# A change to a kernel

A Trainium2 kernel in raw Bass. Each change is traced through the code before it is run; then its result is given, and at the end why.

## The inputs

From the reference program:

~~~python
D_MODEL = 2048
BATCH = 1
SEQ = 256
DEPTH = 1
DEC_BATCH = 8
DEC_SEQ = 1
PAST_LEN = 2048
PAGE_SIZE = 128
D_MIX = D_MODEL
D_HGRN = D_MIX // 2
HGRN_DK = 128
HGRN_DV = 128
HGRN_HEADS = D_HGRN // HGRN_DV
D_FORGET = HGRN_HEADS * HGRN_DK
D_POOL = D_MIX - D_HGRN
POOL_WINDOWS = (2, 4, 8, 16)
N_POOL = len(POOL_WINDOWS)
D_PG = D_POOL // N_POOL
POOL_BUF = max(POOL_WINDOWS) - 1
D_IN = 2 * D_FORGET + 2 * D_HGRN + D_POOL
D_FF = -(-(8 * D_MODEL) // (3 * 256)) * 256
PLE_DIM = 256
CHUNK = 16
EPS = 1e-6
kernel_name = "hymba_hgrn2_multiscale_pool_decoder"
_drawn_inputs = setup_inputs
def setup_inputs(seed: int = 0) -> dict:
    key = jax.random.key(seed)
    ks = jax.random.split(key, 20)
    f32 = jnp.float32
    def nrm(k, shape, scale):
        return jax.random.normal(k, shape, f32) * scale
    def gain(k, shape):
        return 1.0 + 0.02 * jax.random.normal(k, shape, f32)
    return {
        'x_prompt': nrm(ks[0], (BATCH, SEQ, D_MODEL), 1.0),
        'x_sample': nrm(ks[1], (DEC_BATCH, DEC_SEQ, D_MODEL), 1.0),
        'state_hgrn': nrm(ks[2], (DEPTH, DEC_BATCH, HGRN_HEADS, HGRN_DK, HGRN_DV), 0.5),
        'state_pool': nrm(ks[3], (DEPTH, DEC_BATCH, POOL_BUF, D_POOL), 1.0),
        'p_prompt': nrm(ks[4], (DEPTH, BATCH, SEQ, PLE_DIM), 1.0),
        'p_sample': nrm(ks[5], (DEPTH, DEC_BATCH, DEC_SEQ, PLE_DIM), 1.0),
        'g_mix': gain(ks[6], (DEPTH, D_MODEL)),
        'w_in': nrm(ks[7], (DEPTH, D_MODEL, D_IN), D_MODEL ** -0.5),
        'lb_logits': nrm(ks[8], (DEPTH, D_FORGET), 0.5),
        'g_head': gain(ks[9], (DEPTH, HGRN_DV)),
        'w_pool': nrm(ks[10], (DEPTH, N_POOL, D_PG, D_PG), D_PG ** -0.5),
        'pool_scale': gain(ks[11], (DEPTH, D_POOL)),
        'w_out': nrm(ks[12], (DEPTH, D_MIX, D_MODEL), D_MIX ** -0.5),
        'g_ffn': gain(ks[13], (DEPTH, D_MODEL)),
        'w_gate_up': nrm(ks[14], (DEPTH, D_MODEL, 2 * D_FF), D_MODEL ** -0.5),
        'w_down': nrm(ks[15], (DEPTH, D_FF, D_MODEL), D_FF ** -0.5),
        'w_ple': nrm(ks[16], (DEPTH, PLE_DIM, D_MODEL), PLE_DIM ** -0.5),
        'g_ple': gain(ks[17], (DEPTH, D_MODEL)),
        'w_ple_gate': nrm(ks[18], (DEPTH, D_MODEL, D_MODEL), D_MODEL ** -0.5),
        'g_final': gain(ks[19], (D_MODEL,)),
    }
def setup_inputs(seed=0):
    import zlib
    import numpy as np
    out = dict(_drawn_inputs(seed))
    spreads = {}
    factors = {'g_head': 7.106, 'pool_scale': 5.444, 'g_ffn': 4.746, 'g_ple': 7.438, 'g_final': 2.91}
    for name, (base, spread) in spreads.items():
        noise = np.random.default_rng([zlib.crc32(name.encode()), seed]).standard_normal(out[name].shape)
        drawn = base * np.exp(spread * noise) if base else spread * noise
        out[name] = __import__('jax').numpy.asarray(drawn.astype(out[name].dtype))
    for name, factor in factors.items():
        out[name] = (out[name] * factor).astype(out[name].dtype)
    return out
~~~

## The kernel

This version passes the check below. Parts that the changes do not touch are left out, as marked.

~~~python
from contextlib import ExitStack
import numpy as np
import concourse.bass as bass
from concourse import mybir
ALU = mybir.AluOpType
ACT = mybir.ActivationFunctionType
F32 = mybir.dt.float32
F16 = mybir.dt.float16
U8 = mybir.dt.uint8
P = 128
D = 2048
KT = D // P
SEQ = 256
NSAMP = 8
TOK = SEQ + NSAMP
HEADS = 8
DK = 128
PAIRS = HEADS // 2
WINDOWS = (2, 4, 8, 16)
POOL_BUF = max(WINDOWS) - 1
PLE = 256
DFF = 5632
FT = DFF // P
EPS = 1e-6
LEVELS = 8
COLS = 512
BLOCK_KT = 2
TPG = COLS // P
RAW_SLOTS = 4
HL_SLOTS = 8
AHEAD = 4
WSCALE = 1024.0
NSCALE = 8.0
# ... lines 34 to 41 left out
VEC_AT = {}
for _name, _n in VEC_ROWS:
    VEC_AT[_name] = (sum(n for _, n in VEC_ROWS[:len(VEC_AT)]), _n)
NVEC = sum(n for _, n in VEC_ROWS)
class Stage:
    def __init__(self, prev, groups, bpg, closed=False, vstep=None, after_pad=False, dmas=1):
        self.dmas = dmas
        self.groups, self.bpg, self.closed, self.after_pad = groups, bpg, closed, after_pad
# ... lines 50 to 58 left out
        self.t_end = self.t0 + TPG * closings
# ... lines 60 to 84 left out
S_IN = Stage(None, 10, 8)
S_POOL = Stage(S_IN, 1, 2, closed=True)
S_OUT = Stage(S_POOL, 4, 8)
S_PLE = Stage(S_OUT, 1, 4, closed=True)
S_FFN = Stage(S_PLE, DFF // 256, 8, dmas=2)
S_DOWN = Stage(S_FFN, 4, FT // BLOCK_KT, vstep=24)
S_GATE = Stage(S_DOWN, 4, 8, after_pad=True)
# ... lines 92 to 121 left out
def drain_of(name):
    return JOBS[JOB[name]][1], drained_value(JOB[name])
def build(nc, io):
    with ExitStack() as ctx:
        def sb(name, shape, dt=F32):
            return ctx.enter_context(nc.sbuf_tensor(name, shape, dt))
        def sem(name):
            return ctx.enter_context(nc.semaphore(name))
# ... lines 130 to 137 left out
        n_hi = nrm[:, 0:KT * TOK // 2].bitcast(F16).rearrange("p (k t) -> p k t", t=TOK)
        n_lo = nrm[:, KT * TOK // 2:].bitcast(F16).rearrange("p (k t) -> p k t", t=TOK)
        m_hi = mix[:, 0:KT * TOK // 2].bitcast(F16).rearrange("p (k t) -> p k t", t=TOK)
        m_lo = mix[:, KT * TOK // 2:].bitcast(F16).rearrange("p (k t) -> p k t", t=TOK)
        x_tok = xe[:, 0:2 * D].rearrange("p (a d) -> p a d", a=2)
        x_smp = xe[0:NSAMP, 2 * D:3 * D]
        e_all = xe[:, 0:KT * TOK].rearrange("p (k t) -> p k t", t=TOK)
# ... lines 145 to 148 left out
        pd_all = u_all
# ... lines 150 to 152 left out
        xn_tok = big[:, 0:2 * D].rearrange("p (a d) -> p a d", a=2)
        xn_smp = big[0:NSAMP, 2 * D:3 * D]
        ple_tok = big[:, 3 * D:3 * D + 2 * PLE].rearrange("p (a d) -> p a d", a=2)
        ple_smp = big[0:NSAMP, 3 * D + 2 * PLE:3 * D + 3 * PLE]
        vec_rows = big[0:NVEC, 3 * D + 3 * PLE:3 * D + 3 * PLE + P]
        junk = big[:, 4 * D:5 * D]
# ... lines 159 to 162 left out
        pd_hi = nrm[:, 0:HEADS * TOK // 2].bitcast(F16).rearrange("p (k t) -> p k t", t=TOK)
        pd_lo = nrm[:, HEADS * TOK // 2:HEADS * TOK].bitcast(F16).rearrange("p (k t) -> p k t", t=TOK)
# ... lines 165 to 180 left out
        o_tok = sb("o_tok", [P, HEADS, 2, P])
        gate_t = sb("gate_t", [P, TPG, TOK])
        a32 = sb("a32", [P, 2, TOK])
        tg32 = sb("tg32", [P, 2, TOK])
        ident = sb("ident", [P, P])
        ones = sb("ones", [P, P])
# ... lines 187 to 191 left out
        vec = sb("vec", [P, NVEC])
        gm8 = sb("gm8", [P, KT])
        gf8 = sb("gf8", [P, KT])
        gh8 = sb("gh8", [P, 1])
        ps8 = sb("ps8", [P, 8])
        lbt = sb("lbt", [P, 4, 8])
        nomlb = sb("nomlb", [P, 8])
        ss = sb("ss", [P, 3])
        rs = sb("rs", [P, 3])
        rt = sb("rt", [P, HEADS * 2])
        ss_o = sb("ss_o", [P, HEADS, 2])
        rs_o = sb("rs_o", [P, HEADS, 2])
# ... lines 204 to 206 left out
        pt_hi = sb("pt_hi", [P, 2, TOK], F16)
        pt_lo = sb("pt_lo", [P, 2, TOK], F16)
        u_last = o_tok[0:POOL_BUF + NSAMP, 4:8].rearrange("p h a v -> p (h a v)")
        h_sq, h_ssq = a32[:, 0, :], a32[:, 1, :]
        rstd_bc = gate_t[:, TPG - 1, :]
        acc = ctx.enter_context(nc.psum_tensor("acc", [P, TPG, 512], F32))
        wrk = ctx.enter_context(nc.psum_tensor("wrk", [P, JOB_BANKS, 512], F32))
        landed = [sem(f"landed{s}") for s in range(RAW_SLOTS)]
        hi_done, lo_done, used = sem("hi_done"), sem("lo_done"), sem("used")
        acc_done, acc_free = sem("acc_done"), sem("acc_free")
# ... lines 217 to 223 stand in the diff
        const_ready = sem("const_ready")
        sq_ready, mean_ready, rstd_ready, xn_ready = sem("sq_ready"), sem("mean_ready"), sem("rstd_ready"), sem("xn_ready")
        n_hi_ready, n_ready = sem("n_hi_ready"), sem("n_ready")
        lev_ready, zero_ready, kmask_ready = sem("lev_ready"), sem("zero_ready"), sem("kmask_ready")
        sf_ready, sf_out = sem("sf_ready"), sem("sf_out")
        pool_ready, pd_hi_ready, pd_ready = sem("pool_ready"), sem("pd_hi_ready"), sem("pd_ready")
        mix_tmp, mix_hi, mix_ready = sem("mix_tmp"), sem("mix_hi"), sem("mix_ready")
        ut_ready = sem("ut_ready")
        chain = sem("chain")
# ... lines 233 to 239 stand in the diff
            return (a32, tg32)[k % 4 // 2][:, k % 2, :]
        def y_out(eng, k, scaled):
            name = f"yt_{k}"
            eng.wait_ge(job_done, job_value(name))
# ... lines 244 to 247 left out
        def wait_tile(eng, st, i, n, j=0):
            name, value = st.tile_done(i, n, j)
            eng.wait_ge(named[name], value)
        def rows(ap):
            return ap.rearrange("o (k p) n -> p (o k) n", p=P)
        w_in, w_out, w_ple, w_down, w_gate = (rows(io[n]) for n in ("w_in", "w_out", "w_ple", "w_down", "w_ple_gate"))
# ... lines 254 to 257 left out
        def _(sp):
            def load(st, i, j, src, first=False):
                if not first:
                    sp.wait_ge(lo_done, st.block(i, j) - st.raw_before(i, j) + 1)
                s = st.raw_slot(j)
                dst = raw[:, s, :]
                if st.dmas == 2:
                    dst = dst.rearrange("p (k s n) -> p k s n", k=BLOCK_KT, s=2)
                    for half in range(2):
                        sp.dma_start(dst[:, :, half, :], src[:, :, half, :]).then_inc(landed[s], 16)
                    return
                if len(src.shape) == 3:
                    dst = dst.rearrange("p (k n) -> p k n", k=src.shape[1])
                elif len(src.shape) == 4:
                    dst = dst.rearrange("p (g k n) -> p g k n", g=src.shape[1], k=src.shape[2])
# ... lines 273 to 282 stand in the diff
                for j in range(8):
                    load(S_IN, i, j, std(w_in)(i, j))
            for i in range(G_MAIN, S_IN.groups):
                for j in range(8):
# ... lines 287 to 295 stand in the diff
                for j in range(8):
                    load(S_FFN, i, j, gate_up(i, j))
            with sp.Fori(0, S_DOWN.groups) as i:
                for j in range(S_DOWN.bpg):
# ... lines 300 to 318 left out
        def _(pool):
            links = [0]
            def link(ins):
                links[0] += 1
                ins.then_inc(pool_chain, 1)
                pool.wait_ge(pool_chain, links[0])
# ... lines 325 to 330 stand in the diff
            pool.dma_start(io["new_pool_sample"][0, :, 0:POOL_BUF - 1, :], io["state_pool"][0, :, 1:POOL_BUF, :])\
                .then_inc(buf_stored, 16)
            def windows(gs):
                for g in gs:
                    w = WINDOWS[g]
                    u = u_all[:, 2 * g:2 * g + 2, 0:SEQ]
                    src, m, n = u, 1, 0
                    while m < w:
# ... lines 339 to 341 left out
                        src, m, n = dst, 2 * m, n + 1
# ... lines 343 to 348 left out
            for p in range(PAIRS):
                if p == 2:
                    pool.wait_ge(drained["act"], drain_of("ut_1")[1])
                    pool.dma_start(io["new_pool_prompt"][0, 0, :, :], u_last[0:POOL_BUF, :]).then_inc(buf_stored, 16)
                    pool.dma_start(io["new_pool_sample"][0, :, POOL_BUF - 1, :], u_last[POOL_BUF:, :]).then_inc(buf_stored, 16)
# ... lines 354 to 360 stand in the diff
                        k_mask, kv_smp[:, h % 2, :].unsqueeze(1).to_broadcast([4 * NSAMP, NSAMP, P]),
                        delta[:].unsqueeze(2).to_broadcast([4 * NSAMP, NSAMP, P]),
                        ALU.mult).then_inc(kmask_ready, 1)
                    if p >= 2 and h % 2 == 0:
                        pool.wait_ge(job_done, job_value("ut_1"))
# ... lines 366 to 378 left out
            for k in range(KT):
                if k >= 4:
                    pool.wait_ge(n_ready, k - 3)
                nc.gpsimd.tensor_tensor(ntmp(k), h_all[:, k, :], rstd_bc, ALU.mult).then_inc(xn_ready, 1)
            pool.wait_ge(esq_ready, 1)
            n = KT // 2
            while n:
                step = nc.gpsimd.tensor_tensor(e_sq[:, 0:n * TOK], e_sq[:, 0:n * TOK], e_sq[:, n * TOK:2 * n * TOK], ALU.add)
                if n > 1:
                    link(step)
# ... lines 389 to 394 stand in the diff
                act.wait_ge(landed[st.raw_slot(j)], 16 * st.landed(i, j))
                b = st.block(i, j)
                if not (isinstance(b, int) and b < HL_SLOTS):
                    act.wait_ge(used, b - st.hl_before(i, j) + 1)
                nc.scalar.activation(hi[:, st.hl_slot(j), :], raw[:, st.raw_slot(j), :], ACT.Copy,
                                     scale=WSCALE).then_inc(hi_done, 1)
# ... lines 401 to 404 left out
            def group(st, i, evac, nxt=None, between=None):
                for j in range(AHEAD, st.bpg):
                    split(st, i, j)
                    if between and j == AHEAD + 1:
                        between()
                if nxt is None:
                    for j in range(AHEAD):
                        split(st, i + 1, j)
                else:
                    for j in range(min(AHEAD, nxt.bpg)):
                        split(nxt, 0, j)
# ... lines 416 to 453 stand in the diff
            with act.Fori(4, G_MAIN) as i:
                group(S_IN, i, lambda: None)
            for p in range(PAIRS):
                i = G_MAIN + p
# ... lines 458 to 476 left out
                for h in range(2):
                    for a in range(2):
                        nc.scalar.activation(gate_t[:, 2 * h + a, 0:P], o_ps[:, h, a, :], ACT.Square,
                                             accum_out=ss_o[:, 2 * p + h, a:a + 1])
# ... lines 481 to 488 left out
                act.wait_ge(drained["act"], drain_of(f"sf_{p}")[1])
                act.dma_start(io["new_hgrn_prompt"][0, 0, 2 * p:2 * p + 2].rearrange("h d v -> d h v"), s_final[:])\
                    .then_inc(sf_out, 16)
                if p == 1:
                    for n in range(2):
                        wait_job(f"ut_{n}")
# ... lines 495 to 518 stand in the diff
                    .then_inc(mix_hi, 1)
            for k in range(KT // 2, KT):
                x_tile(k)
            with act.Fori(0, S_OUT.groups - 1) as i:
                group(S_OUT, i, lambda: None)
            group(S_OUT, S_OUT.groups - 1, lambda: None, S_PLE)
            act.wait_ge(acc_free, S_PLE.t0)
            for j in range(4):
                split(S_FFN, 0, j)
                for n in range(TPG):
# ... lines 529 to 549 stand in the diff
            last = S_GATE.groups - 1
# ... lines 551 to 557 stand in the diff
                y_out(act, k, lambda out, src, scale: nc.scalar.activation(out, src, ACT.Copy, scale=scale))
        @block.vector
        def _(dve):
            links = [0]
            stt, ts, tt = nc.vector.scalar_tensor_tensor, nc.vector.tensor_scalar, nc.vector.tensor_tensor
            def link(ins):
                if isinstance(ins, str):
                    dve.wait_ge(drained["dve"], drain_of(ins)[1])
                    return
                links[0] += 1
                ins.then_inc(chain, 1)
                dve.wait_ge(chain, links[0])
            def split(st, i, j):
                dve.wait_ge(hi_done, st.block(i, j) + 1)
                stt(lo[:, st.hl_slot(j), :], raw[:, st.raw_slot(j), :], WSCALE, hi[:, st.hl_slot(j), :],
                    ALU.mult, ALU.subtract).then_inc(lo_done, 1)
            def group(st, i, evac, nxt=None, between=None):
                later = [(st, i, j) for j in range(AHEAD, st.bpg)]
                later += [(st, i + 1, j) for j in range(AHEAD)] if nxt is None else \
                    [(nxt, 0, j) for j in range(min(AHEAD, nxt.bpg))]
                for n, s in enumerate(later):
                    split(*s)
                    if between:
                        between(n)
                evac()
            def wait_job(name):
                dve.wait_ge(job_done, job_value(name))
            def newton(r, v, tmp):
                link(stt(tmp, r, -0.5, r, ALU.mult, ALU.mult))
                link(tt(tmp, tmp, v, ALU.mult))
                return stt(r, tmp, 1.5, r, ALU.add, ALU.mult)
            def rstd_row(name, n):
                link(drain(ts(h_sq, bank(name)[:, 0:TOK], 1.0 / D, EPS, ALU.mult, ALU.add), name))
                nc.vector.reciprocal(rstd_bc, h_sq).then_inc(mean_ready, 1)
                dve.wait_ge(rstd_ready, n)
                return newton(rstd_bc, h_sq, tg32[:, 0, :])
            def drain(ins, name):
                ins.then_inc(drained["dve"], 1)
                return name
            def bank(name):
# ... lines 598 to 603 stand in the diff
            def v(name):
                at, n = VEC_AT[name]
                return vec[:, at:at + n]
# ... lines 607 to 625 stand in the diff
            link(tt(lbt[:, 2, :], lbt[:, 1, :], lbt[:, 2, :], ALU.mult))
# ... lines 627 to 638 stand in the diff
                drain(stt(pt_lo[:, k, :], bank(f"pt_{k}")[:, 0:TOK], NSCALE, pt_hi[:, k, :],
                          ALU.mult, ALU.subtract), f"pt_{k}")
            def one(x, i, n=0):
                return x[:, bass.ds(i * TPG + n, 1)]
            def tile_of(x, i, n):
                return one(x, i, n).rearrange("p a t -> p (a t)")
# ... lines 645 to 754 left out
            for p in range(PAIRS):
# ... lines 756 to 764 left out
                    else:
                        evac_copy(u_all, i, 6)
                group(S_IN, i, finish, S_POOL if i == 9 else None, lambda n: pair_step(p, n))
# ... lines 768 to 773 stand in the diff
                if p == 2:
                    wait_job("ut_1")
                    u_s = u_all[:, :, SEQ:TOK]
                    link(tt(sb_sum[:], sb_sum[:], u_s, ALU.add))
                    for g, w in enumerate(WINDOWS):
                        s = slice(2 * g, 2 * g + 2)
                        last = stt(u_all[:, s, SEQ:TOK], sb_sum[:, s, :], 1.0 / w, u_all[:, s, SEQ:TOK],
                                   ALU.mult, ALU.subtract)
                    last.then_inc(pd_ready, 1)
            dve.wait_ge(drained["dve"], drain_of(f"os_{PAIRS - 1}")[1])
            tt(o_sq[:], o_smp[:], o_smp[:], ALU.mult).then_inc(osq_ready, 1)
# ... lines 785 to 796 stand in the diff
                for a in range(2):
                    ts(o_tok[:, h, a, :], o_tok[:, h, a, :], rs_o[:, h, a:a + 1], None, ALU.mult).then_inc(xn_o, 1)
            dve.wait_ge(rstd_ready, 4)
            link(newton(o_sq[:], o_ms[:], sb_sum[:]))
            link(tt(o_smp[:], o_smp[:], o_sq[:], ALU.mult))
# ... lines 802 to 815 stand in the diff
                wait_job(name)
                stt(tmp, bank(name).rearrange("p (h t) -> p h t", h=2), gh8[:, 0:1],
                    sg_all[:, 2 * j:2 * j + 2, 0:SEQ], ALU.mult, ALU.mult).then_inc(mix_tmp, 1)
                dve.wait_ge(mix_tmp, j + 1)
                dve.wait_ge(mix_hi, 8 + j + 1)
                drain(tt(m_lo[:, 2 * j:2 * j + 2, 0:SEQ], tmp, m_hi[:, 2 * j:2 * j + 2, 0:SEQ], ALU.subtract), name)
# ... lines 822 to 824 left out
            def evac_out(i):
                for n in range(TPG):
                    wait_tile(dve, S_OUT, i, n)
                    h = tile_of(h_all, i, n)
                    stt(h, acc[:, n, 0:TOK], C_N, h, ALU.mult, ALU.add).then_inc(acc_free, 1)
                    dve.wait_ge(acc_free, S_OUT.tile(i, n) + 1)
                    tt(h_sq, h, h, ALU.mult).then_inc(out_chain, 1)
                    dve.wait_ge(out_chain, (i * TPG + n) * 2 + 1)
                    tt(h_ssq, h_ssq, h_sq, ALU.add).then_inc(out_chain, 1)
            with dve.Fori(0, S_OUT.groups - 1) as i:
# ... lines 835 to 845 stand in the diff
                for n in range(2):
                    dve.wait_ge(gate_ready, i * 2 + (24 + n + 1))
                    stt(tg32[:, n, :], acc[:, n, 0:TOK], C_FFN, gate_t[:, n, :], ALU.mult, ALU.mult).then_inc(acc_free, 1)
                dve.wait_ge(acc_free, S_FFN.tile(i, 2))
                for n in range(2):
                    wait_tile(dve, S_FFN, i, 2 + n)
# ... lines 852 to 854 left out
                ts(fh, a32[:], 1.0, None, ALU.mult).then_inc(ffn_chain, 1)
                dve.wait_ge(ffn_chain, i + 1)
                tt(ff_lo[:, bass.ds(i * 2, 2), :], a32[:], fh, ALU.subtract).then_inc(ff_ready, 1)
            dve.wait_ge(buf_stored, 16 * 3)
            with dve.Fori(0, S_FFN.groups - 1) as i:
                group(S_FFN, i, lambda: evac_ffn(i))
# ... lines 861 to 871 stand in the diff
                    wait_tile(dve, S_DOWN, i, n)
                    h, nh = tile_of(h_all, i, n), tile_of(n_hi, i, n)
                    stt(h, acc[:, n, 0:TOK], C_FF, h, ALU.mult, ALU.add).then_inc(acc_free, 1)
                    dve.wait_ge(acc_free, S_DOWN.tile(i, n) + 1)
                    ts(nh, h, HSCALE, None, ALU.mult).then_inc(down_chain, 1)
                    dve.wait_ge(down_chain, i * TPG + (n + 1))
                    stt(tile_of(n_lo, i, n), h, HSCALE, nh, ALU.mult, ALU.subtract).then_inc(n_ready, 1)
            with dve.Fori(0, S_DOWN.groups - 1) as i:
                group(S_DOWN, i, lambda: evac_down(i))
            last_down = S_DOWN.groups - 1
            group(S_DOWN, last_down, lambda: evac_down(last_down), S_GATE)
            def evac_gate(i):
# ... lines 884 to 897 stand in the diff
            for j in range(AHEAD, 8):
                split(S_GATE, last_gate, j)
            evac_gate(last_gate)
            dve.wait_ge(gate_chain, KT * 3)
# ... lines 902 to 914 left out
        def _(pe):
            mm = nc.tensor.matmul
            def stream(st, i, x_hi, x_lo, ready=None, layout=None):
                for j in range(st.bpg):
                    pe.wait_ge(lo_done, st.block(i, j) + 1)
                    if ready:
                        ready(j)
                    for n in range(TPG):
                        if j == 0 or st.closed:
                            t = st.tile(i, n, j)
                            if not (isinstance(t, int) and t < TPG):
                                pe.wait_ge(acc_free, t - (TPG - 1))
                        out = acc[:, n, 0:TOK]
                        for kk in range(BLOCK_KT):
                            at, kt = layout(j, n, kk) if layout else (kk * COLS + n * P, BLOCK_KT * j + kk)
                            wh = hi[:, st.hl_slot(j), at:at + P]
                            wl = lo[:, st.hl_slot(j), at:at + P]
                            first = kk == 0 and (j == 0 or st.closed)
                            final = kk == BLOCK_KT - 1 and (j == st.bpg - 1 or st.closed)
                            mm(out, wh, x_hi[:, kt, :], start=first, stop=False)
                            mm(out, wh, x_lo[:, kt, :], start=False, stop=False)
                            last = mm(out, wl, x_hi[:, kt, :], start=False, stop=final)
                        if n == TPG - 1:
                            last.then_inc(used, 1)
                        elif final:
                            last.then_inc(acc_done, 1)
            def job(name):
                n = JOB[name]
                if n >= JOB_BANKS:
                    pe.wait_ge(drained[JOBS[n - JOB_BANKS][1]], drained_value(n - JOB_BANKS))
                return wrk[:, n % JOB_BANKS, :]
            def tokens_to_features(out, src, smp, k):
# ... lines 947 to 963 stand in the diff
            out = job("sb")
            for k in range(8):
                last = mm(out[:, k * NSAMP:(k + 1) * NSAMP], buf_tok[:, k * P:(k + 1) * P], win_sel[:, k // 2, :],
                          start=True, stop=True)
            last.then_inc(job_done, 1)
            def sample_kv(p):
                pe.wait_ge(kv4_ready, 1)
                out = job(f"kv_{p}")[0:4 * NSAMP, 0:256].bitcast(F16)
                for n, src in enumerate((k4, k4, v4, v4)):
                    last = nc.tensor.transpose(out[:, n * P:(n + 1) * P],
                                               src[:, 2 * p + n % 2].rearrange("p a b -> p (a b)"), ident16[:])
                last.then_inc(job_done, 1)
            def prompt_v(p):
                out = job(f"vt_{p}")
                for n in range(4):
                    last = nc.tensor.transpose(out[:, n * P:(n + 1) * P],
# ... lines 980 to 1013 left out
            for p in range(PAIRS):
# ... lines 1015 to 1041 left out
                for h in range(2):
                    mm(out[:, h * P:(h + 1) * P], k_end_tok[:, h, 0, :], v_tok[:, h, 0, :], start=True, stop=False)
                    last = mm(out[:, h * P:(h + 1) * P], k_end_tok[:, h, 1, :], v_tok[:, h, 1, :], start=False, stop=True)
# ... lines 1045 to 1047 left out
                for h in range(2):
                    for b in range(NSAMP):
                        n = h * NSAMP + b
                        last = mm(out[:, n:n + 1], state[:, h, b, :], q_all[:, pair[h], SEQ + b:SEQ + b + 1],
                                  start=True, stop=True)
                last.then_inc(job_done, 1)
                if p == 1:
                    pe.wait_ge(acc_free, 8 * TPG)
                    for n in range(2):
                        out = job(f"ut_{n}")
                        for k in range(4):
# ... lines 1059 to 1092 stand in the diff
            pe.wait_ge(esum_ready, 1)
            mm(out[:, 0:TOK], ones[:], e_sq[:, 0:TOK], start=True, stop=True).then_inc(job_done, 1)
            with pe.Fori(0, S_DOWN.groups) as i:
                stream(S_DOWN, i, ff_hi, ff_lo, ready=lambda j: pe.wait_ge(ff_ready, j + 1))
            with pe.Fori(0, S_GATE.groups) as i:
                stream(S_GATE, i, n_hi, n_lo, ready=lambda j: pe.wait_ge(n_ready, KT + 2 * j + 2))
            out = job("ys")
            pe.wait_ge(gate_chain, KT * 3)
            for n in range(3):
                m = P if n < 2 else NSAMP
                last = mm(out[0:m, n:n + 1], h_ssq[:, n * P:n * P + m], ones[:, 0:1], start=True, stop=True)
# ... lines 1104 to 1136 left out
    arrays, io = {}, {}
# ... lines 1138 to 1140 left out
        io[name] = nc.dram_tensor(f"in_{name}_dram", a.shape, mybir.dt.from_np(a.dtype), kind="ExternalInput").ap()
    for name, shape in _OUTS:
        io[name] = nc.dram_tensor(f"out_{name}_dram", shape, F32, kind="ExternalOutput").ap()
# ... lines 1144 to 1146 left out
~~~

## The check

Each version is built for the chip and then run in the instruction-level simulator with its race detector on. The run must end, and the outputs must be finite and agree with the reference within bounds. A version can fail by a data race, a semaphore race, a deadlock, NaN or inf, wrong values, a read of memory that it has not written, or a refusal by the build. The simulator fills memory that was never written with NaN and refuses most reads of bytes that still belong to an earlier tile.

## Change 1, to the kernel above

~~~diff
--- before.py
+++ after.py
@@ -217,7 +217,8 @@
         gate_ready = sem("gate_ready")
         job_done = sem("job_done")
         drained = {"act": sem("drained_act"), "dve": sem("drained_dve")}
-        x_in, c_in, v_in, p_in, buf_in = sem("x_in"), sem("c_in"), sem("v_in"), sem("p_in"), sem("buf_in")
+        x_in = [sem("x_in0"), sem("x_in1"), sem("x_in_smp")]
+        id_in, c_in, v_in, p_in, buf_in = sem("id_in"), sem("c_in"), sem("v_in"), sem("p_in"), sem("buf_in")
         state_in = [sem("state_in0"), sem("state_in1")]
         state_out = [sem("state_out0"), sem("state_out1")]
         stored, buf_stored = sem("stored"), sem("buf_stored")
@@ -233,7 +234,8 @@
         pool_chain = sem("pool_chain")
         esq_ready, esum_ready = sem("esq_ready"), sem("esum_ready")
         out_chain, ffn_chain, down_chain, gate_chain = (sem(n) for n in ("out_chain", "ffn_chain", "down_chain", "gate_chain"))
-        osq_ready, kv4_ready, xn_bc, rs_final = sem("osq_ready"), sem("kv4_ready"), sem("xn_bc"), sem("rs_final")
+        e_rstd, e_ready, osq_ready, kv4_ready, xn_bc, rs_final = sem("e_rstd"), sem("e_ready"), sem("osq_ready"), sem("kv4_ready"), sem("xn_bc"), sem("rs_final")
+        rs0_ready, xn_act = sem("rs0_ready"), sem("xn_act")
         ff_ready, hg_ready, xn_o = sem("ff_ready"), sem("hg_ready"), sem("xn_o")
         named = {"used": used, "acc_done": acc_done}
         def ntmp(k):
@@ -273,10 +275,12 @@
                 sp.dma_start(dst, src).then_inc(landed[s], 16)
             def std(w):
                 return lambda i, j: w[:, 2 * j:2 * j + 2, bass.ds(i * COLS, COLS)]
+            def out_block(j):
+                return (j + 4) % 8
             def gate_up(i, j):
                 return w_gu[:, 2 * j:2 * j + 2, :, bass.ds(i * 256, 256)]
-            sp.dma_start(x_tok[:, 0, :], io["x_prompt"][0, 0:P, :]).then_inc(x_in, 16)
-            sp.dma_start(x_tok[:, 1, :], io["x_prompt"][0, P:SEQ, :]).then_inc(x_in, 16)
+            sp.dma_start(x_tok[:, 0, :], io["x_prompt"][0, 0:P, :]).then_inc(x_in[0], 16)
+            sp.dma_start(x_tok[:, 1, :], io["x_prompt"][0, P:SEQ, :]).then_inc(x_in[1], 16)
             for j in range(8):
                 load(S_IN, 0, j, std(w_in)(0, j), first=j < RAW_SLOTS)
             with sp.Fori(1, G_MAIN) as i:
@@ -287,9 +291,9 @@
                     load(S_IN, i, j, std(w_in)(G_COLS[i - G_MAIN], j))
             for j in range(2):
                 load(S_POOL, 0, j, w_pool[:, 2 * j:2 * j + 2, :, :])
-            with sp.Fori(0, S_OUT.groups) as i:
+            for i in range(S_OUT.groups):
                 for j in range(8):
-                    load(S_OUT, i, j, std(w_out)(i, j))
+                    load(S_OUT, i, j, std(w_out)(i, out_block(j)))
             for j in range(4):
                 load(S_PLE, 0, j, w_ple[:, :, j * COLS:(j + 1) * COLS])
             with sp.Fori(0, S_FFN.groups) as i:
@@ -325,6 +329,7 @@
             def load_state(h):
                 pool.dma_start(state[:, h % 2, :, :], io["state_hgrn"][0, :, h, :, :].rearrange("b d v -> d b v"))\
                     .then_inc(state_in[h % 2], 16)
+            pool.wait_ge(lo_done, 8)
             load_state(0)
             load_state(1)
             pool.dma_start(buf_tok, io["state_pool"][0].rearrange("b j c -> (b j) c")).then_inc(buf_in, 16)
@@ -354,7 +359,7 @@
                 for h in (2 * p, 2 * p + 1):
                     if h % 2 == 0:
                         pool.wait_ge(drained["dve"], drain_of(f"kv_{p}")[1])
-                        pool.wait_ge(c_in, 16 * 5)
+                        pool.wait_ge(c_in, 16 * 4)
                     if h:
                         pool.wait_ge(job_done, job_value(f"ou_{h - 1}_1"))
                     nc.gpsimd.tensor_tensor(
@@ -389,6 +394,10 @@
                 else:
                     step.then_inc(esum_ready, 1)
                 n //= 2
+            pool.wait_ge(e_rstd, 1)
+            for k in range(KT):
+                last = nc.gpsimd.tensor_tensor(e_all[:, k, :], e_all[:, k, :], rstd_bc, ALU.mult)
+            last.then_inc(e_ready, 1)
         @block.scalar
         def _(act):
             def split(st, i, j):
@@ -416,38 +425,38 @@
                 evac()
             def wait_job(name):
                 act.wait_ge(job_done, job_value(name))
-            act.dma_start(x_smp, io["x_sample"][:, 0, :]).then_inc(x_in, 16)
+            act.dma_start(x_smp, io["x_sample"][:, 0, :]).then_inc(x_in[2], 16)
+            act.dma_start(ident[:], io["c_ident"]).then_inc(id_in, 16)
             for name, n in VEC_ROWS:
                 at = VEC_AT[name][0]
                 src = io[name].rearrange("a (k p) -> (a k) p", p=P) if name != "g_final" else \
                     io[name].rearrange("(k p) -> k p", p=P)
                 act.dma_start(vec_rows[at:at + n, :], src).then_inc(v_in, 16)
-            act.dma_start(ident[:], io["c_ident"]).then_inc(c_in, 16)
             act.dma_start(masks_f, io["c_masks"]).then_inc(c_in, 16)
             act.dma_start(rcnt[:], io["c_rcnt"]).then_inc(c_in, 16)
             act.dma_start(win_sel[:], io["c_win"]).then_inc(c_in, 16)
             act.dma_start(delta[:], io["c_delta"]).then_inc(c_in, 16)
             act.dma_start(ple_tok, io["p_prompt"][0, 0].rearrange("(a p) d -> p a d", p=P)).then_inc(p_in, 16)
             act.dma_start(ple_smp, io["p_sample"][0, :, 0, :]).then_inc(p_in, 16)
-            act.wait_ge(x_in, 48)
             act.wait_ge(const_ready, 1)
-            for a in range(2):
-                if a:
-                    act.wait_ge(sq_ready, a)
-                nc.scalar.activation(junk, x_tok[:, a, :], ACT.Square, accum_out=ss[:, a:a + 1]).then_inc(sq_ready, 1)
-            act.wait_ge(sq_ready, 2)
-            nc.scalar.activation(junk[0:NSAMP, :], x_smp, ACT.Square, accum_out=ss[0:NSAMP, 2:3]).then_inc(sq_ready, 1)
+            for n, a in enumerate((2, 0, 1)):
+                act.wait_ge(x_in[a], 16)
+                if n:
+                    act.wait_ge(sq_ready, n)
+                m, src = (NSAMP, x_smp) if a == 2 else (P, x_tok[:, a, :])
+                nc.scalar.activation(junk[0:m, :], src, ACT.Square, accum_out=ss[0:m, a:a + 1]).then_inc(sq_ready, 1)
             act.wait_ge(mean_ready, 1)
             nc.scalar.activation(rs[:], rs[:], ACT.Sqrt).then_inc(rstd_ready, 1)
-            act.wait_ge(mean_ready, 2)
-            nc.scalar.activation(lbt[:, 1, :], lbt[:, 0, :], ACT.Exp).then_inc(rstd_ready, 1)
-            for j in range(AHEAD):
-                split(S_IN, 0, j)
+            act.wait_ge(rs0_ready, 1)
+            nc.scalar.activation(xn_tok[:, 1, :], x_tok[:, 1, :], ACT.Copy, scale=rs[:, 1:2]).then_inc(xn_act, 1)
             act.wait_ge(const_ready, 2)
             for k in range(KT):
+                if k % 4 == 0:
+                    split(S_IN, 0, k // 4)
                 wait_job(f"n1_{k}")
                 nc.scalar.activation(n_hi[:, k, :], wrk[:, JOB[f"n1_{k}"] % JOB_BANKS, 0:TOK], ACT.Copy,
                                      scale=gm8[:, k:k + 1]).then_inc(n_hi_ready, 1)
+            nc.scalar.activation(lbt[:, 1, :], lbt[:, 0, :], ACT.Exp).then_inc(rstd_ready, 1)
             group(S_IN, 0, lambda: gates(S_IN, 0, range(TPG), C_N))
             with act.Fori(1, 4) as i:
                 group(S_IN, i, lambda: gates(S_IN, i, range(TPG), C_N))
@@ -495,24 +504,24 @@
                         nc.scalar.activation(u_last[:, n * 512:(n + 1) * 512],
                                              wrk[0:POOL_BUF + NSAMP, JOB[f"ut_{n}"] % JOB_BANKS, :], ACT.Copy)\
                             .then_inc(drained["act"], 1)
+            act.wait_ge(mean_ready, 2)
+            nc.scalar.activation(rs_o[:], rs_o[:], ACT.Sqrt).then_inc(rstd_ready, 1)
+            for j in range(2):
+                for b in (2 * j, 2 * j + 1):
+                    split(S_OUT, 0, b)
+                for n in range(TPG):
+                    wait_tile(act, S_POOL, 0, n, j)
+                    k = TPG * j + n
+                    nc.scalar.activation(m_hi[:, 8 + k, :], acc[:, n, 0:TOK], ACT.Copy, scale=ps8[:, k:k + 1])\
+                        .then_inc(mix_hi, 1)
             act.wait_ge(mean_ready, 3)
-            nc.scalar.activation(rs_o[:], rs_o[:], ACT.Sqrt).then_inc(rstd_ready, 1)
-            act.wait_ge(mean_ready, 4)
             nc.scalar.activation(o_sq[:], o_sq[:], ACT.Sqrt).then_inc(rstd_ready, 1)
-            for j in range(AHEAD):
-                split(S_OUT, 0, j)
             def x_tile(k):
                 wait_job(f"xt_{k}")
                 nc.scalar.activation(h_all[:, k, :], wrk[:, JOB[f"xt_{k}"] % JOB_BANKS, 0:TOK], ACT.Copy)\
                     .then_inc(drained["act"], 1)
             for k in range(KT // 2):
                 x_tile(k)
-            for j in range(2):
-                for n in range(TPG):
-                    wait_tile(act, S_POOL, 0, n, j)
-                    k = TPG * j + n
-                    nc.scalar.activation(m_hi[:, 8 + k, :], acc[:, n, 0:TOK], ACT.Copy, scale=ps8[:, k:k + 1])\
-                        .then_inc(mix_hi, 1)
             for j in range(PAIRS):
                 act.wait_ge(mix_tmp, j + 1)
                 nc.scalar.activation(m_hi[:, 2 * j:2 * j + 2, 0:SEQ], (a32, tg32)[j % 2][:, :, 0:SEQ], ACT.Copy)\
@@ -529,21 +538,23 @@
                     wait_tile(act, S_PLE, 0, n, j)
                     nc.scalar.activation(e_all[:, TPG * j + n, :], acc[:, n, 0:TOK], ACT.Copy, scale=C_N)\
                         .then_inc(acc_free, 1)
-            act.wait_ge(mean_ready, 5)
-            nc.scalar.activation(rstd_bc, rstd_bc, ACT.Sqrt).then_inc(rstd_ready, 1)
-            for k in range(KT):
-                act.wait_ge(xn_ready, 3 + k + 1)
-                nc.scalar.activation(n_hi[:, k, :], ntmp(k), ACT.Copy, scale=gf8[:, k:k + 1]).then_inc(n_hi_ready, 1)
+                if j == 0:
+                    act.wait_ge(mean_ready, 4)
+                    nc.scalar.activation(rstd_bc, rstd_bc, ACT.Sqrt).then_inc(rstd_ready, 1)
+                for k in ((), range(0, 4), range(4, 8), range(8, KT))[j]:
+                    act.wait_ge(xn_ready, 2 + k + 1)
+                    nc.scalar.activation(n_hi[:, k, :], ntmp(k), ACT.Copy, scale=gf8[:, k:k + 1]).then_inc(n_hi_ready, 1)
             act.wait_ge(acc_free, S_PLE.t_end)
             nc.scalar.activation(e_sq, xe[:, 0:KT * TOK], ACT.Square).then_inc(esq_ready, 1)
             with act.Fori(0, S_FFN.groups - 1) as i:
                 group(S_FFN, i, lambda: gates(S_FFN, i, range(2), C_FFN))
             group(S_FFN, S_FFN.groups - 1, lambda: gates(S_FFN, S_FFN.groups - 1, range(2), C_FFN), S_DOWN)
-            act.wait_ge(mean_ready, 6)
+            act.wait_ge(mean_ready, 5)
             nc.scalar.activation(rstd_bc, rstd_bc, ACT.Sqrt).then_inc(rstd_ready, 1)
             with act.Fori(0, S_DOWN.groups - 1) as i:
                 group(S_DOWN, i, lambda: None)
             group(S_DOWN, S_DOWN.groups - 1, lambda: None, S_GATE)
+            act.wait_ge(e_ready, 1)
             group(S_GATE, 0, lambda: gates(S_GATE, 0, range(TPG), C_H))
             with act.Fori(1, S_GATE.groups - 1) as i:
                 group(S_GATE, i, lambda: gates(S_GATE, i, range(TPG), C_H))
@@ -551,7 +562,7 @@
             for j in range(AHEAD, 8):
                 split(S_GATE, last, j)
             gates(S_GATE, last, range(TPG), C_H)
-            act.wait_ge(mean_ready, 7)
+            act.wait_ge(mean_ready, 6)
             nc.scalar.activation(rs[:], rs[:], ACT.Sqrt).then_inc(rstd_ready, 1)
             act.wait_ge(rs_final, 1)
             for k in range(1, KT, 2):
@@ -598,6 +609,16 @@
                 return wrk[:, JOB[name] % JOB_BANKS, :]
             nc.vector.memset(ones[:], 1.0)
             nc.vector.memset(ss[:], 1.0).then_inc(const_ready, 1)
+            dve.wait_ge(sq_ready, 3)
+            link(ts(ss[:], ss[:], 1.0 / D, EPS, ALU.mult, ALU.add))
+            nc.vector.reciprocal(rs[:], ss[:]).then_inc(mean_ready, 1)
+            dve.wait_ge(rstd_ready, 1)
+            newton(rs[:], ss[:], rt[:, 0:3]).then_inc(rs0_ready, 1)
+            dve.wait_ge(rs0_ready, 1)
+            dve.wait_ge(x_in[2], 16)
+            dve.wait_ge(x_in[0], 16)
+            ts(xn_smp, x_smp, rs[0:NSAMP, 2:3], None, ALU.mult).then_inc(xn_ready, 1)
+            ts(xn_tok[:, 0, :], x_tok[:, 0, :], rs[:, 0:1], None, ALU.mult).then_inc(xn_ready, 1)
             wait_job("vec")
             drain(nc.vector.tensor_copy(vec[:], bank("vec")[:, 0:NVEC]), "vec")
             dve.wait_ge(drained["dve"], 1)
@@ -607,19 +628,17 @@
             ts(gf8[:], v("g_ffn"), NSCALE, None, ALU.mult)
             ts(gh8[:], v("g_head"), NSCALE, None, ALU.mult)
             ts(ps8[:], v("pool_scale"), NSCALE * C_N, None, ALU.mult)
-            ts(gm8[:], v("g_mix"), NSCALE, None, ALU.mult).then_inc(const_ready, 1)
-            dve.wait_ge(sq_ready, 3)
-            link(ts(ss[:], ss[:], 1.0 / D, EPS, ALU.mult, ALU.add))
-            nc.vector.reciprocal(rs[:], ss[:]).then_inc(mean_ready, 1)
-            tt(lbt[:, 0, :], v("lb_logits"), v("lb_logits"), ALU.subtract).then_inc(mean_ready, 1)
-            dve.wait_ge(rstd_ready, 1)
-            link(newton(rs[:], ss[:], rt[:, 0:3]))
-            dve.wait_ge(x_in, 48)
-            ts(xn_tok[:, 0, :], x_tok[:, 0, :], rs[:, 0:1], None, ALU.mult).then_inc(xn_ready, 1)
-            ts(xn_tok[:, 1, :], x_tok[:, 1, :], rs[:, 1:2], None, ALU.mult).then_inc(xn_ready, 1)
-            ts(xn_smp, x_smp, rs[0:NSAMP, 2:3], None, ALU.mult).then_inc(xn_ready, 1)
+            link(ts(gm8[:], v("g_mix"), NSCALE, None, ALU.mult))
+            tt(lbt[:, 0, :], v("lb_logits"), v("lb_logits"), ALU.subtract).then_inc(const_ready, 1)
+            dve.wait_ge(const_ready, 2)
+            for k in range(KT):
+                if k % 4 == 0:
+                    split(S_IN, 0, k // 4)
+                dve.wait_ge(n_hi_ready, k + 1)
+                drain(stt(n_lo[:, k, :], bank(f"n1_{k}")[:, 0:TOK], gm8[:, k:k + 1], n_hi[:, k, :],
+                          ALU.mult, ALU.subtract), f"n1_{k}")
             dve.wait_ge(rstd_ready, 2)
-            dve.wait_ge(c_in, 80)
+            dve.wait_ge(c_in, 64)
             nc.vector.tensor_copy(ident16[:], ident[:])
             link(nc.vector.tensor_copy(masks[:], masks_f))
             link(nc.vector.reciprocal(lbt[:, 2, :], lbt[:, 1, :]))
@@ -627,12 +646,6 @@
             link(tt(lbt[:, 0, :], lbt[:, 2, :], lbt[:, 2, :], ALU.subtract))
             link(ts(lbt[:, 3, :], lbt[:, 0, :], -1.0, 1.0, ALU.mult, ALU.add))
             ts(nomlb[:], lbt[:, 3, :], -1.0, None, ALU.mult)
-            for j in range(AHEAD):
-                split(S_IN, 0, j)
-            for k in range(KT):
-                dve.wait_ge(n_hi_ready, k + 1)
-                drain(stt(n_lo[:, k, :], bank(f"n1_{k}")[:, 0:TOK], gm8[:, k:k + 1], n_hi[:, k, :],
-                          ALU.mult, ALU.subtract), f"n1_{k}")
             for k in range(2):
                 wait_job(f"pt_{k}")
                 link(ts(pt_hi[:, k, :], bank(f"pt_{k}")[:, 0:TOK], NSCALE, None, ALU.mult))
@@ -768,6 +781,9 @@
                 take_scores(p, LEVELS - 2)
                 take_scores(p, LEVELS - 1)
                 head_states(2 * p + 1)
+                if p == PAIRS - 1:
+                    dve.wait_ge(pd_hi_ready, 1)
+                    stt(pd_lo, pd_all, NSCALE, pd_hi, ALU.mult, ALU.subtract).then_inc(pd_ready, 1)
                 wait_job(f"os_{p}")
                 drain(nc.vector.tensor_copy(o_smp[:, 2 * p:2 * p + 2, :],
                                             bank(f"os_{p}")[:, 0:16].rearrange("p (h b) -> p h b", h=2)), f"os_{p}")
@@ -785,12 +801,18 @@
             dve.wait_ge(drained["act"], drain_of(f"o_{PAIRS - 1}")[1])
             link(ts(ss_o[:], ss_o[:], 1.0 / P, EPS, ALU.mult, ALU.add))
             nc.vector.reciprocal(rs_o[:], ss_o[:]).then_inc(mean_ready, 1)
+            for j in range(2):
+                for b in (2 * j, 2 * j + 1):
+                    split(S_OUT, 0, b)
+                for n in range(TPG):
+                    k = TPG * j + n
+                    dve.wait_ge(mix_hi, k + 1)
+                    stt(m_lo[:, 8 + k, :], acc[:, n, 0:TOK], ps8[:, k:k + 1], m_hi[:, 8 + k, :],
+                        ALU.mult, ALU.subtract).then_inc(acc_free, 1)
             wait_job("oss")
             link(drain(ts(o_ms[:], bank("oss")[:, 0:64].rearrange("p (h b) -> p h b", b=NSAMP), 1.0 / P, EPS,
                           ALU.mult, ALU.add), "oss"))
             nc.vector.reciprocal(o_sq[:], o_ms[:]).then_inc(mean_ready, 1)
-            dve.wait_ge(pd_hi_ready, 1)
-            stt(pd_lo, pd_all, NSCALE, pd_hi, ALU.mult, ALU.subtract).then_inc(pd_ready, 1)
             dve.wait_ge(rstd_ready, 3)
             link(newton(rs_o[:], ss_o[:], rt[:].rearrange("p (h a) -> p h a", a=2)))
             for h in range(HEADS):
@@ -802,14 +824,6 @@
             link(stt(o_smp[:], o_smp[:], gh8[:, 0:1], sg_all[:, :, SEQ:TOK], ALU.mult, ALU.mult))
             link(nc.vector.tensor_copy(m_hi[:, 0:HEADS, SEQ:TOK], o_smp[:]))
             tt(m_lo[:, 0:HEADS, SEQ:TOK], o_smp[:], m_hi[:, 0:HEADS, SEQ:TOK], ALU.subtract).then_inc(mix_ready, 1)
-            for j in range(AHEAD):
-                split(S_OUT, 0, j)
-            for j in range(2):
-                for n in range(TPG):
-                    k = TPG * j + n
-                    dve.wait_ge(mix_hi, k + 1)
-                    stt(m_lo[:, 8 + k, :], acc[:, n, 0:TOK], ps8[:, k:k + 1], m_hi[:, 8 + k, :],
-                        ALU.mult, ALU.subtract).then_inc(acc_free, 1)
             for j in range(PAIRS):
                 name = f"ot_{j}"
                 tmp = (a32, tg32)[j % 2][:, :, 0:SEQ]
@@ -835,11 +849,11 @@
                 group(S_OUT, i, lambda: evac_out(i))
             last_out = S_OUT.groups - 1
             group(S_OUT, last_out, lambda: evac_out(last_out), S_PLE)
-            for j in range(4):
-                split(S_FFN, 0, j)
             wait_job("hs")
             rstd_row("hs", 5).then_inc(xn_bc, 1)
             for k in range(KT):
+                if k % 4 == 0:
+                    split(S_FFN, 0, k // 4)
                 dve.wait_ge(n_hi_ready, KT + k + 1)
                 stt(n_lo[:, k, :], ntmp(k), gf8[:, k:k + 1], n_hi[:, k, :], ALU.mult, ALU.subtract).then_inc(n_ready, 1)
             def evac_ffn(i):
@@ -861,11 +875,8 @@
             group(S_FFN, S_FFN.groups - 1, lambda: evac_ffn(S_FFN.groups - 1), S_DOWN)
             dve.wait_ge(ff_ready, S_FFN.groups)
             wait_job("es")
-            link(rstd_row("es", 6))
-            gp = VEC_AT["g_ple"][0]
-            for k in range(KT):
-                last = stt(e_all[:, k, :], e_all[:, k, :], vec[:, gp + k:gp + k + 1], rstd_bc, ALU.mult, ALU.mult)
-            link(last)
+            rstd_row("es", 6).then_inc(e_rstd, 1)
+            dve.wait_ge(e_rstd, 1)
             nc.vector.memset(h_ssq, 0.0)
             def evac_down(i):
                 for n in range(TPG):
@@ -884,14 +895,17 @@
                 for n in range(TPG):
                     dve.wait_ge(gate_ready, i * TPG + (68 + n + 1))
                     h = tile_of(h_all, i, n)
-                    tt(tg32[:, 0, :], gate_t[:, n, :], tile_of(e_all, i, n), ALU.mult).then_inc(acc_free, 1)
+                    stt(tg32[:, 0, :], gate_t[:, n, :], one(g_ple, i, n), tile_of(e_all, i, n),
+                        ALU.mult, ALU.mult).then_inc(acc_free, 1)
                     dve.wait_ge(acc_free, S_GATE.tile(i, n) + 1)
                     tt(h, h, tg32[:, 0, :], ALU.add).then_inc(gate_chain, 1)
                     dve.wait_ge(gate_chain, (i * TPG + n) * 3 + 1)
                     tt(h_sq, h, h, ALU.mult).then_inc(gate_chain, 1)
                     dve.wait_ge(gate_chain, (i * TPG + n) * 3 + 2)
                     tt(h_ssq, h_ssq, h_sq, ALU.add).then_inc(gate_chain, 1)
-            group(S_GATE, 0, lambda: evac_gate(0))
+            at, n = VEC_AT["g_ple"]
+            g_ple = vec[:, at:at + n]
+            group(S_GATE, 0, lambda: (dve.wait_ge(e_ready, 1), evac_gate(0)))
             with dve.Fori(1, S_GATE.groups - 1) as i:
                 group(S_GATE, i, lambda: evac_gate(i))
             last_gate = S_GATE.groups - 1
@@ -947,17 +961,21 @@
                 for a in range(2):
                     nc.tensor.transpose(out[:, a * P:(a + 1) * P], src[:, a, k * P:(k + 1) * P], ident[:])
                 return nc.tensor.transpose(out[:, SEQ:TOK], smp[:, k * P:(k + 1) * P], ident[0:NSAMP, 0:NSAMP])
-            pe.wait_ge(c_in, 80)
+            pe.wait_ge(id_in, 16)
             pe.wait_ge(v_in, 16 * len(VEC_ROWS))
             nc.tensor.transpose(job("vec")[:, 0:NVEC], vec_rows, ident[0:NVEC, 0:NVEC]).then_inc(job_done, 1)
-            pe.wait_ge(xn_ready, 3)
-            for k in range(KT):
-                tokens_to_features(job(f"n1_{k}"), xn_tok, xn_smp, k).then_inc(job_done, 1)
-            pe.wait_ge(p_in, 32)
-            for k in range(2):
-                tokens_to_features(job(f"pt_{k}"), ple_tok, ple_smp, k).then_inc(job_done, 1)
-            pe.wait_ge(drained["dve"], drain_of(f"n1_{KT - 1}")[1])
-            stream(S_IN, 0, n_hi, n_lo)
+            pe.wait_ge(xn_ready, 2)
+            pe.wait_ge(xn_act, 1)
+            def first_jobs(j):
+                if j < 4:
+                    for k in range(4 * j, 4 * j + 4):
+                        tokens_to_features(job(f"n1_{k}"), xn_tok, xn_smp, k).then_inc(job_done, 1)
+                if j == 3:
+                    pe.wait_ge(p_in, 32)
+                    for k in range(2):
+                        tokens_to_features(job(f"pt_{k}"), ple_tok, ple_smp, k).then_inc(job_done, 1)
+                pe.wait_ge(drained["dve"], drain_of(f"n1_{2 * j + 1}")[1])
+            stream(S_IN, 0, n_hi, n_lo, ready=first_jobs)
             with pe.Fori(1, G_MAIN) as i:
                 stream(S_IN, i, n_hi, n_lo)
             pe.wait_ge(buf_in, 16)
@@ -1059,34 +1077,41 @@
                             last = nc.tensor.transpose(out[0:POOL_BUF + NSAMP, k * P:(k + 1) * P],
                                                        u_all[:, 4 * n + k, SEQ - POOL_BUF:TOK], ident[:])
                         last.then_inc(job_done, 1)
+            pe.wait_ge(pd_ready, 2)
+            stream(S_POOL, 0, pd_hi, pd_lo,
+                   layout=lambda j, n, kk: ((n // 2 * 2 + kk) * 256 + n % 2 * P, 2 * (2 * j + n // 2) + kk))
             out = job("oss")
             pe.wait_ge(osq_ready, 1)
             mm(out[:, 0:64], ones[:], o_sq[:].rearrange("p h b -> p (h b)"), start=True, stop=True).then_inc(job_done, 1)
             for k in range(KT // 2):
                 tokens_to_features(job(f"xt_{k}"), x_tok, x_smp, k).then_inc(job_done, 1)
-            pe.wait_ge(pd_ready, 2)
-            stream(S_POOL, 0, pd_hi, pd_lo,
-                   layout=lambda j, n, kk: ((n // 2 * 2 + kk) * 256 + n % 2 * P, 2 * (2 * j + n // 2) + kk))
-            for j in range(PAIRS):
-                out = job(f"ot_{j}")
-                pe.wait_ge(xn_o, 4 * (j + 1))
-                for n in range(4):
-                    last = nc.tensor.transpose(out[:, n * P:(n + 1) * P], o_tok[:, 2 * j + n // 2, n % 2, :], ident[:])
-                last.then_inc(job_done, 1)
-            for k in range(KT // 2, KT):
-                tokens_to_features(job(f"xt_{k}"), x_tok, x_smp, k).then_inc(job_done, 1)
-            def mix_wait(j):
+            def out_jobs(j):
                 if j == 0:
+                    pe.wait_ge(acc_free, S_POOL.t_end)
+                if j in (1, 2):
+                    for q in (2 * j - 2, 2 * j - 1):
+                        out = job(f"ot_{q}")
+                        pe.wait_ge(xn_o, 4 * (q + 1))
+                        for n in range(4):
+                            last = nc.tensor.transpose(out[:, n * P:(n + 1) * P], o_tok[:, 2 * q + n // 2, n % 2, :], ident[:])
+                        last.then_inc(job_done, 1)
+                if j in (2, 3):
+                    for k in range(4 * j, 4 * j + 4):
+                        tokens_to_features(job(f"xt_{k}"), x_tok, x_smp, k).then_inc(job_done, 1)
+                if j == 4:
                     pe.wait_ge(drained["dve"], drain_of(f"ot_{PAIRS - 1}")[1])
                     pe.wait_ge(mix_ready, 1)
-                if j >= 4:
-                    pe.wait_ge(acc_free, S_POOL.t_end)
-            with pe.Fori(0, S_OUT.groups) as i:
-                stream(S_OUT, i, m_hi, m_lo, ready=mix_wait)
-            stream(S_PLE, 0, pt_hi, pt_lo, layout=lambda j, n, kk: (kk * COLS + n * P, kk))
-            out = job("hs")
-            pe.wait_ge(out_chain, 2 * KT)
-            mm(out[:, 0:TOK], ones[:], h_ssq, start=True, stop=True).then_inc(job_done, 1)
+            def out_layout(j, n, kk):
+                return kk * COLS + n * P, BLOCK_KT * ((j + 4) % 8) + kk
+            stream(S_OUT, 0, m_hi, m_lo, ready=out_jobs, layout=out_layout)
+            with pe.Fori(1, S_OUT.groups) as i:
+                stream(S_OUT, i, m_hi, m_lo, layout=out_layout)
+            def sum_h(j):
+                if j == 1:
+                    out = job("hs")
+                    pe.wait_ge(out_chain, 2 * KT)
+                    mm(out[:, 0:TOK], ones[:], h_ssq, start=True, stop=True).then_inc(job_done, 1)
+            stream(S_PLE, 0, pt_hi, pt_lo, ready=sum_h, layout=lambda j, n, kk: (kk * COLS + n * P, kk))
             with pe.Fori(0, S_FFN.groups) as i:
                 stream(S_FFN, i, n_hi, n_lo, ready=lambda j: pe.wait_ge(n_ready, 2 * j + 2))
             out = job("es")
~~~

### Trace

1. Hunks in order.
- Semaphores: `x_in` becomes a list of three. `id_in`, `e_rstd`, `e_ready`, `rs0_ready` and `xn_act` are new, a net seven more.
- SP: each x load gets its own semaphore. `w_out` blocks load in order `(j + 4) % 8`, unrolled.
- Pool: waits `lo_done` 8 before the state loads, waits `c_in` at 64, and gets a new in-place `e_all * rstd_bc` loop.
- ACT: ident is loaded early, the squares run in order 2, 0, 1, `xn_tok[:,1]` is made on ACT, the S_IN splits interleave with n1, Exp moves later, the S_POOL evacuation moves earlier, and the PLE evacuation interleaves with `n_hi`.
- DVE: the rs chain comes first, n_lo interleaves with splits, `pd_lo` comes earlier, `m_lo` of the pool half comes earlier, and g_ple goes into `evac_gate`.
- PE: n1, ot, xt and hs jobs move inside streams, S_POOL precedes oss, and S_OUT uses `out_layout`.

2. Input loads. Each `x_in[a]` takes one DMA of 16, so a wait of 16 means all of it. ACT waits `x_in[a]` before each Square. `junk` is reused behind `sq_ready` 1 and 2. DVE waits `x_in[2]` and `x_in[0]`. ACT's copy of `x_tok[:,1]` follows its own `x_in[1]` wait.

3. First rs. DVE waits `sq_ready` 3, links the `ss` update, and the reciprocal gives `mean_ready` 1. ACT Sqrt gives `rstd_ready` 1. Newton ends in `rs0_ready`, awaited by both ACT and DVE. `ss` column 2 above partition 8 holds the memset 1.0, and ACT writes only after `const_ready` 1. PE waits `xn_ready` 2 and `xn_act` 1, which covers all three pieces.

4. Does a `mean_ready` or `rstd_ready` count slip? DVE increments are now rs 1, rs_o 2, o_sq 3, hs 4, es 5, final 6. ACT waits 1, 2, 3, 4, 5, 6. `rstd_ready` stays rs 1, Exp 2, rs_o 3, o_sq 4, hs 5, es 6, and `rstd_row` uses 5 and 6. The counts agree. `xn_ready` starts at 2, and ACT waits `2 + k + 1`.

5. `const_ready` 2 now sits on the `lbt[:,0]` subtraction, issued after `link(ts(gm8...))`. It therefore covers both gm8 for n_hi and `lbt[:,0]` for Exp.

6. Constants. PE dropped `c_in` 80 and still reads `win_sel` in job sb. What orders that? DVE waits `c_in` 64 after its n1 loop and before it issues splits of blocks 4 to 7. PE's `stream(S_IN, 0)` at j=4 waits `lo_done` 5, so win_sel has landed before sb. The four remaining c loads total 64. `ident16` is copied from `ident` with no `id_in` wait on DVE, but `wait_job("vec")` precedes it and PE waited `id_in` for that job. Pool's `lo_done` 8 wait is also behind the DVE `c_in` wait.

7. S_IN group 0 as a possible cycle. PE j=0 waits `lo_done` 1; ACT and DVE split block 0 at k=0 before waiting on n1_0. PE issues n1_0..3, then waits for n1_1 to drain, which it does. At j=1, `lo_done` 2 needs the split at k=4, which needs only n1_0..3. At j=3, n1_12..15 and pt_0..1 go out; their banks, four in `wrk` as the eight PSUM banks imply, need earlier n1 drains only. At j=4, `lo_done` 5 needs DVE past `rstd_ready` 2 (ACT's Exp after n1_15) and past pt_1, both already issued. At j=7 the wait is for n1_15. No cycle. `2 * j + 1` covers kt 2j and 2j+1.

8. Pool waits `lo_done` 8 before state and buf_tok. PE reads buf_tok after `buf_in`, following the main S_IN groups, so blocks 0 to 7 do not depend on it.

9. Pair 3. `pd_lo` covers fp32 columns 1056 to 2111 of nrm, inside `n_hi` (0 to 2111). Is PE still reading n_hi? `group(S_IN, 9...)` has run `finish`, which evacuates after the last S_IN tiles, so the reads are over. The pd_hi writer is in lines left out. Its wait precedes DVE's os_3 drain, and no printed Pool line waits on that drain. PE waits `pd_ready` 2: one increment at p=2, one here.

10. S_POOL before oss. PE j=0 needs S_IN tiles freed, done. j=1 needs S_POOL tiles 0..3 freed by DVE, which needs `mix_hi` 1..4 from ACT. ACT first needs `mean_ready` 2, given by DVE before its own loop, then splits of S_OUT 0 and 1. These reuse slots whose readers are earlier blocks. oss follows; DVE then gives `mean_ready` 3, and ACT drains xt_0..7. Nothing circular.

11. S_OUT group 0. j 0..3 read kt 8..15; `acc_free >= S_POOL.t_end` at j=0 covers m_hi and m_lo there, since DVE waited `mix_hi`. j=1 issues ot_0, ot_1; j=2 issues ot_2, ot_3, xt_8..11; j=3 issues xt_12..15: the old job order. j=4 reads kt 0 after ot_3 drained and `mix_ready`. Block 4's split on ACT follows x_tile(15), whose transpose went out at j=3. SP's `out_block` and PE's `out_layout` use the same permutation, so weights and activations pair. Accumulation in acc survives the interleaved wrk jobs, since a start clears only its own bank, as the Trainium skill's PSUM page says.

12. S_PLE. At j=1 PE emits hs after `out_chain` 32. ACT at j=0 splits S_FFN 0, frees four tiles, then waits `mean_ready` 4. DVE splits S_FFN 0 at k=0, 1 at k=4, 2 at k=8, 3 at k=12; ACT did those at its j=0, 1, 2, 3, each before the n_hi range that DVE needs next. At j=1 ACT waits tile j=1, issued right after hs; k 0..3 follow. At j=3, k 8..15: Pool's ntmp(k) needs `n_ready` k-3, served by DVE as ACT proceeds. No cycle. `h_ssq` is overwritten by Pool only after `xn_bc`, behind hs.

13. The new Pool loop. `e_all` was last read by ACT's Square, covered by `esq_ready`. `rstd_bc` is complete by `e_rstd`. Does ACT's gate into `gate_t[:, 3]` overwrite it early? `act.wait_ge(e_ready, 1)` stands before S_GATE group 0; S_FFN gates use tiles 0 and 1 only. Each Q7 core runs its own partitions in order and the increment needs all eight, as the Trainium skill's GPSIMD page describes, so the last increment covers all 16 products. Operands are SBUF, legal for Pool.

14. `evac_gate` reads e_all after the DVE `e_ready` wait in the group 0 lambda. The product gate * g_ple * (e * rstd) is the old one reordered. The scalar `one(g_ple, i, n)` is [P, 1] with a register offset inside Fori. `one` is an existing helper with a default n. Whether unseen lines already use it as a scalar cannot be told. `g_ple` is bound before the first call.

15. Left out: where `masks_f` and `mix` alias other buffers. The masks copy moved after n_lo and four splits, and pool-half m_hi/m_lo writes moved earlier. No printed line shows an overlap.

16. Weighing. Every count, job order and wait chain followed closes. The riskiest new access is Pool's read of `rstd_bc` against ACT's gates, closed by `act.wait_ge(e_ready, 1)`. Residual risk is aliasing in unseen lines, or a hidden wait around pd_hi. The forecast is a pass.

Verdict before the run: it passes the check (chance of passing: 82 in 100).

### Result

The version passed the check.

## Why change 1 passed

A near version failed with a data race:

~~~text
RaceCondition: Single-core race (core 0)
WRITE(gate_t) without proper synchronization with prior op READ(gate_t) which is Pool instruction #105, but this WRITE is only synchronized with Pool instructions through #89.
Prior Instruction I-857 :  PL TensorTensor out=[dt.float32@xe_set+3960:[[6144, 128], [1, 264]]] in=[dt.float32@xe_set+3960:[[6144, 128], [1, 264]], dt.float32@gate_t_set+792:[[1056, 128], [1, 264]]] op=AluOpType.mult  update:S[e_ready]++1
[cut]
~~~

From that version to this one:

~~~diff
--- before.py
+++ after.py
@@ -555,4 +555,5 @@
                 group(S_DOWN, i, lambda: None)
             group(S_DOWN, S_DOWN.groups - 1, lambda: None, S_GATE)
+            act.wait_ge(e_ready, 1)
             group(S_GATE, 0, lambda: gates(S_GATE, 0, range(TPG), C_H))
             with act.Fori(1, S_GATE.groups - 1) as i:
~~~

The change moves the `e_all` scaling from DVE to Pool. Pool's 16 products read `rstd_bc`, which is `gate_t[:, TPG - 1, :]`. ACT writes that same tile as its fourth gate in S_GATE group 0, `gates(S_GATE, 0, range(TPG), C_H)`. The earlier S_FFN gates use only `range(2)`, so they miss it.

What keeps it right is `act.wait_ge(e_ready, 1)` before that group; Pool increments `e_ready` on its last product. DVE's own `e_ready` wait stands in `evac_gate`'s lambda, and ACT does not wait for it before writing the gates.

The near version differs only by this ACT line. Its message names Pool #105, reading `gate_t` at offset 792 = 3 × 264 and `xe` at 3960 = 15 × 264. That is product k = 15, with `rstd_bc` as its operand. ACT's write was ordered only through Pool #89, and 105 − 89 = 16, so all 16 products lay outside the order. The code and the message give the rule: a write to a reused tile must follow the completion of its last reader on another engine. The Trainium skill's overview likewise treats engines as parallel unless a semaphore joins them.

On a chip. No chip run of this version is shown, and a pass in the simulator leaves that open.

The trace in hindsight. The forecast was right. Step 13 decided it: it asked whether ACT's gate into `gate_t[:, 3]` could come early and closed this with `act.wait_ge(e_ready, 1)`, the line the near version lacks. Three points rest on unprinted lines. Step 12's "overwritten by Pool only after xn_bc" needs a Pool wait that is not shown. Step 7 takes the bank count of `wrk` as four, though `JOB_BANKS` is not printed. Step 9 leaves the `pd_hi` wait open. The pass settles, for the simulator, the aliasing doubt of step 15, the `pd_hi` doubt and the register-offset `g_ple` scalar of step 14.

To carry over. When work that reads a tile aliased to another buffer moves to a different engine, find the next writer of that tile and check that the writer's own engine waits for the moved reader's last instruction. A wait on a third engine counts only if the writer in turn waits for that engine.
